# A change to a kernel

A Trainium2 kernel in raw Bass. Each change is traced through the code before it is run; then its result is given, and at the end why.

## The inputs

From the reference program:

~~~python
D_MODEL = 1024
BATCH = 1
SEQ = 256
DEPTH = 1
N_MOD = 6
EPS = 1e-6
GM_CHUNK = 128
GM_HEAD = 128
GM_GROUPS = D_MODEL // GM_HEAD
GM_WIDTH = GM_GROUPS * GM_HEAD
SSM_INNER = 2 * D_MODEL
SSM_HEAD_DIM = 64
SSM_HEADS = SSM_INNER // SSM_HEAD_DIM
SSM_GROUPS = 8
SSM_STATE = 128
SSM_CONV = 4
SSM_CHUNK = 128
CONV_DIM = SSM_INNER + 2 * SSM_GROUPS * SSM_STATE
D_FF = 4 * D_MODEL
IN_SIZES = (GM_WIDTH, GM_WIDTH, SSM_INNER, CONV_DIM, SSM_HEADS, D_MODEL, D_MODEL)
IN_WIDTH = sum(IN_SIZES)
DEPTH_2 = 2
N_MIXERS = 3
D_FF_2 = 2816
LN_EPS = 1e-5
DEEPNORM_ALPHA = (2 * DEPTH_2) ** 0.25
DEEPNORM_BETA = (8 * DEPTH_2) ** -0.25
A_HEADS = 8
A_HEAD_DIM = D_MODEL // A_HEADS
MOBA_BLOCK = 256
MOBA_TOPK = 3
MOBA_Q_CHUNK = 32
REL_BUCKETS = 32
REL_MAX_EXACT = REL_BUCKETS // 2
REL_MAX_DIST = 128
POOL_WINDOWS = (2, 4, 8, 16)
POOL_GROUP = D_MODEL // len(POOL_WINDOWS)
C_HEADS = 4
C_HEAD_DIM = D_MODEL // C_HEADS
C_CONV = 4
C_CHUNK = 64
_drawn_inputs = setup_inputs
def setup_inputs(seed=0):
    out = dict(first_inputs(seed))
    for name, value in second_inputs(seed + 1).items():
        if name != "x":
            out[name + "_2"] = value
    return out
def setup_inputs(seed=0):
    import zlib
    import numpy as np
    out = dict(_drawn_inputs(seed))
    spreads = {}
    factors = {'b_mod': 3.4,
     'gm_norm_w': 22.004,
     'gm_bs': 4.761,
     'conv_b': 8.0,
     'd_skip': 6.682,
     'ssm_norm_w': 6.571,
     'rel_bias_2': 4.799}
    for name, (base, spread) in spreads.items():
        noise = np.random.default_rng([zlib.crc32(name.encode()), seed]).standard_normal(out[name].shape)
        drawn = base * np.exp(spread * noise) if base else spread * noise
        out[name] = jnp.asarray(drawn.astype(out[name].dtype))
    for name, factor in factors.items():
        out[name] = (out[name] * factor).astype(out[name].dtype)
    return out
~~~

## The kernel

This version passes the check below. Parts that the changes do not touch are left out, as marked.

~~~python
import concourse.bass as bass
from concourse import mybir
from contextlib import ExitStack
F32 = mybir.dt.float32
F32R = mybir.dt.float32r
ACT = mybir.ActivationFunctionType
ALU = mybir.AluOpType
AX = mybir.AxisListType
P = 128
T = 256
TT = T // P
D = 1024
KD = D // P
# ... lines 14 to 19 left out
LN_EPS = 1e-5
# ... lines 21 to 82 left out
COUNTED = {
    "activated": ("relu2", "glu"),
    "operand": ("relu2", "glu"),
# ... lines 86 to 90 left out
def before(sem, stage):
    mixed = 4 if sem == "operand" else 0
# ... lines 93 to 100 left out
    for stage, g, p in DENSE:
# ... lines 102 to 129 left out
def two_blocks(nc, panels, x_in, c_in, cols_in, heads_in, ws_in, bs_in, wdt_in, rel_in, onehot_in, inv_in,
               skew, out):
    ctx = ExitStack()
    with ctx:
# ... lines 134 to 141 left out
        part = sb("part", [P, 2, T])
# ... lines 143 to 226 left out
        banks = ctx.enter_context(nc.psum_tensor("banks", [P, 2 * BANKS, CHUNK], F32))
# ... lines 228 to 237 left out
        vec_step = sem("vec_step")
        S = {n: sem(n) for n in (
            "x_loaded params_loaded c_loaded late_loaded consts_ready c_silu c_zero "
            "v_folded x_folded rel_hi rel_split v_log mod_used mod_summed mod_rowed mod_turned mod_taken ws_loaded dt_got silu_done mix_sum "
            "norm_whole stat_log mean_sum x_early squares stat_sums stat_var stat_root stat_mean norm_part norm_centred norm_y norm_hi norm_lo norm_x "
            "ident_r_ready "
            "sgu_vn sgu_vt sgu_vcopy sgu_mix sgu_y sgu_hi sgu_lo ws_masked "
            "wdt_hi wdt_lo dt_raw dt_y dt_exp dt_one dt_ln dt_ea dt_a pick_set bs_clear bs_rounded bs_split y_log cum_done cum_got cum_hi cum_lo "
            "cb_done cb_copied xt_done xdt_done row_done exp_done never_set m_done y_done y_skip "
            "y_gated y_sq y_sums y_var y_root y_f y_hi y_lo "
# ... lines 248 to 254 stand in the diff
        ev8 = ev[:, :, :, :].rearrange("p a b t -> p (a b) t")
        def mod_bank(j):
            k = MOD_ORDER.index(j)
            return MOD_AT[k % 2 if k < 4 else 0]
        def decay(n):
            flat = ev[:, :, :, :].rearrange("p a b t -> p (a b t)")
            return flat[:, n % 2 * 6 * P:(n % 2 + 1) * 6 * P]
        def mod_rows(j):
            k = MOD_ORDER.index(j)
            if k == len(MOD_ORDER) - 1:
                return part[:, :, :].rearrange("p a t -> p (a t)")
# ... lines 266 to 268 left out
        def stat_bank(stage):
            if stage in ("x", "v"):
                return {"x": 4, "v": 7}[stage]
            return BANKS * ((FIRST_GROUP[INDEX[stage] + 1] - 1) % 2)
# ... lines 273 to 324 left out
        def run(eng, s, split, take_up):
            kb, n, kind = STAGES[s][1:4]
            if kb == 8:
                def body(g, u, turn):
                    split(*ahead(s, g, u, turn, 0))
# ... lines 330 to 332 left out
                    elif last:
                        split(*ahead(s, g, u, turn, 1), halves=(0,))
                        take_up(s, g, (FIRST_GROUP[s] + u) % 2)
                        split(*ahead(s, g, u, turn, 1), halves=(1,))
                    else:
                        split(*ahead(s, g, u, turn, 1))
# ... lines 339 to 341 left out
            for q in range(FIRST_PANEL[s], FIRST_PANEL[s + 1]):
# ... lines 343 to 345 left out
                if a < PANELS and not alone:
                    split(a, a % RAW, a % SPLIT, raw_turn(a), halves=(0,) if last else (0, 1))
# ... lines 348 to 350 left out
                if a < PANELS and last and not alone:
                    split(a, a % RAW, a % SPLIT, raw_turn(a), halves=(1,))
        def split_after(split, stage_name, half):
            q = FIRST_PANEL[INDEX[stage_name] + 1] - 1 + SPLIT
            if q < PANELS:
                split(q, *raw_place(q), halves=(half,))
        @block.sync
        def _(sp):
            sp.dma_start(c_f[:, :], c_in).then_inc(S["c_loaded"], 16)
            sp.dma_start(rel[0:32, :], rel_in).then_inc(S["rel_loaded"], 16)
            sp.dma_start(onehot[:, :], onehot_in).then_inc(S["rel_loaded"], 16)
            sp.dma_start(cols[:, :], cols_in).then_inc(S["params_loaded"], 16)
            sp.dma_start(xb, x_in).then_inc(S["x_loaded"], 16)
            for r in range(RAW):
                sp.dma_start(raw[:, r, :], panels[r]).then_inc(loaded[r], 16)
            for q in range(RAW, len(PLAN) + RAW):
                name, g, p = PLAN[q - RAW]
                if name == "mod" and MOD_ORDER.index(g) < ROWS:
                    sp.wait_ge(S["mod_used"], 2 * MOD_ORDER.index(g) + p + 1)
                elif name == "mod":
                    sp.wait_ge(S["mod_summed"], 2 * (MOD_ORDER.index(g) - ROWS) + p + 1)
                else:
                    sp.wait_ge(panel_lo, 2 * (AT[name, g, p] + 1))
                sp.dma_start(raw[:, q % RAW, :], panels[q]).then_inc(loaded[q % RAW], 16)
            def refill(n, r):
                sp.wait_ge(panel_lo, 2 * (RAW * n + r - RAW - MODS + 1))
                sp.dma_start(raw[:, r, :], panels[RAW * n + r]).then_inc(loaded[r], 16)
            whole = PANELS + MODS
            with sp.Fori(len(PLAN) // RAW + 1, whole // RAW) as n:
                for r in range(RAW):
                    refill(n, r)
# ... lines 382 to 388 stand in the diff
        @block.gpsimd
        def _(pool):
            pool.memset(c_r[:, :, :], 0.0).then_inc(S["c_zero"], 1)
            pool.memset(ident[:, :], 0.0).then_inc(S["consts_ready"], 1)
            pool.memset(ones[:, :], 1.0).then_inc(S["consts_ready"], 1)
            pool.memset(mean_w[:, :], 1.0 / D).then_inc(S["consts_ready"], 1)
            pool.memset(gmean_w[:, :], 1.0 / T).then_inc(S["consts_ready"], 1)
            pool.memset(tri[:, :], 1.0).then_inc(S["consts_ready"], 1)
            pool.wait_ge(S["consts_ready"], 5)
            pool.affine_select(out=ident[:, :], in_=ident[:, :], compare_op=ALU.not_equal, fill=1.0,
                               base=0, pattern=[[-1, P]], channel_multiplier=1).then_inc(S["consts_ready"], 1)
# ... lines 400 to 420 left out
            pool.tensor_tensor(bs_r[32:33, :], bs[32:33, :], bs_r[32:33, :], ALU.subtract).then_inc(S["bs_split"], 1)
            pool.wait_ge(S["bs_split"], 1)
            pool.wait_ge(S["squares"], 2 * KD)
            pool.tensor_tensor(sq[:, 0:4, :], sq[:, 0:4, :], sq[:, 4:8, :], ALU.add).then_inc(S["v_folded"], 1)
            pool.wait_ge(S["v_folded"], 1)
            pool.tensor_tensor(sq[:, 0:2, :], sq[:, 0:2, :], sq[:, 2:4, :], ALU.add).then_inc(S["v_folded"], 1)
# ... lines 427 to 429 left out
            def y_lo(g):
                two = slice(2 * g, 2 * g + 2)
                pool.wait_ge(S["y_hi"], g + 1)
                pool.tensor_tensor(YB[:, two, 1, :], xbc[:, two, :], YB[:, two, 0, :], ALU.subtract)\
# ... lines 434 to 453 left out
            def add_first_group(n):
# ... lines 455 to 457 left out
                pool.wait_ge(S["squares"], KD * n + BANKS)
                pool.wait_ge(S["stat_sums"], n)
                total = part[:, :, :]
                for b in range(1, 5):
                    if b > 1:
                        pool.wait_ge(S["norm_part"], done + b - 1)
                    if b >= BANKS:
                        pool.wait_ge(S["squares"], KD * n + b + 1)
                    pool.tensor_tensor(total, XS[:, 0, :, :] if b == 1 else total, XS[:, b, :, :], ALU.add)\
                        .then_inc(S["norm_part"], 1)
            pool.wait_ge(half_used, 2 * FIRST_PANEL[INDEX["ff1"]])
            pool.dma_start(inv[:, :, :], inv_in).then_inc(S["inv_loaded"], 16)
            add_first_group(3)
            for i in range(6):
                if NORMED[i + 2] in SUMMED_AHEAD:
                    add_first_group(4 + i)
                if NORMED[i + 2] == "down2":
                    pool.wait_ge(half_used, 2 * FIRST_PANEL[INDEX["pool_in"]])
                    pool.memset(pu[:, :, 0:PAD], 0.0).then_inc(S["pads_clear"], 1)
                    pool.memset(pw[:, :, 0:PAD], 0.0).then_inc(S["pads_clear"], 1)
                if i < 5:
                    pool.wait_ge(S["norm_lo"], KD * (4 + i))
                for m in range(KD if i < 5 else 0):
# ... lines 481 to 486 stand in the diff
                         blocks=range(BANKS)):
                def product(b, c):
                    acc = banks[:, BANKS * group_u + b, 0:T]
                    at = c * CHUNK + b * P
                    kk = k + c - chunks[0]
                    if ready is not None and b == 0:
                        ready(kk + 1)
                    pe.matmul(acc, w_lo[:, panel_slot, at:at + P], operand[:, kk, 0, :],
                              start=starts and c == chunks[0], stop=False)
                    pe.matmul(acc, w_hi[:, panel_slot, at:at + P], operand[:, kk, 1, :], start=False, stop=False)
                    return pe.matmul(acc, w_hi[:, panel_slot, at:at + P], operand[:, kk, 0, :],
                                     start=False, stop=stops and c == chunks[-1])
                def whole_block(c):
# ... lines 500 to 502 left out
                    for acc, at in accs:
                        pe.matmul(acc, w_lo[:, panel_slot, at:at + P], operand[:, kk, 0, :],
                                  start=starts and c == chunks[0], stop=False)
                        pe.matmul(acc, w_hi[:, panel_slot, at:at + P], operand[:, kk, 0, :], start=False, stop=False)
                    ready(kk + 1)
                    for acc, at in accs:
                        last = pe.matmul(acc, w_hi[:, panel_slot, at:at + P], operand[:, kk, 1, :], start=False,
                                         stop=stops and c == chunks[-1])
                    return last
                if each is not None:
                    pe.wait_ge(panel_lo, 2 * q + 1)
                    for b in blocks:
                        for c in range(4):
# ... lines 516 to 520 left out
                            elif c == 3:
# ... lines 522 to 540 left out
            def stage_k8(name, operand, ready=None, rounded=None):
                s = INDEX[name]
                def body(g, u, turn):
                    for p in range(2):
# ... lines 545 to 547 left out
                        if name == "pool_in" and g == 1 and p == 1:
                            products((FIRST_GROUP[s] + u) % 2, FIRST_PANEL[s] + 3, split_slot(s, u, p), operand, 4, False, True,
                                     each=S["pool_block"], blocks=POOL_BLOCKS)
                            continue
                        products((FIRST_GROUP[s] + u) % 2, FIRST_PANEL[s] + 2 * g + p, split_slot(s, u, p), operand, 4 * p,
# ... lines 553 to 568 left out
            def operand_of(name, blocks):
                return lambda k: pe.wait_ge(operand_lo, before("operand", INDEX[name]) + -(-k // blocks))
            def stage_long(name, operand, kb, ready):
                s = INDEX[name]
                for q in range(panels_of(STAGES[s])):
# ... lines 574 to 576 left out
                    for g, chunks in parts.items():
# ... lines 578 to 582 left out
                        products((FIRST_GROUP[s] + g) % 2, FIRST_PANEL[s] + q, (FIRST_PANEL[s] + q) % SPLIT, operand, k,
                                 k == 0, k + len(chunks) == kb, chunks=chunks,
                                 each=bank_done if k + len(chunks) == kb and by_bank(s, g) else None)
            def plan_half(q, half, operand, ready=None):
# ... lines 587 to 589 left out
                for h, bank in enumerate(PLAN_BANKS[stage, g]):
# ... lines 591 to 593 left out
                    for b in (2 * h, 2 * h + 1):
                        acc = banks[:, bank, b % 2 * T:b % 2 * T + T]
                        for c in (2 * half, 2 * half + 1):
# ... lines 597 to 600 left out
                            pe.matmul(acc, w_lo[:, q % SPLIT, at:at + P], operand[:, k, 0, :],
                                      start=p == 0 and c == 0 and b % 2 == 0, stop=False)
                            pe.matmul(acc, w_hi[:, q % SPLIT, at:at + P], operand[:, k, 1, :], start=False, stop=False)
                            last = pe.matmul(acc, w_hi[:, q % SPLIT, at:at + P], operand[:, k, 0, :], start=False,
# ... lines 605 to 629 left out
            def stats(n, mean, stage=None):
                b = stat_bank(stage)
                if stage in NORMED:
# ... lines 633 to 635 left out
                    def whole(at, i, start):
                        pe.wait_ge(S["norm_whole"], k + 1)
                        return pe.matmul(at, mean_w[:, :], part[:, i, :], start=start, stop=i == 0 and not start)
                    pe.wait_ge(bank_x, (BANKS - 1) * (k + 1))
                    if mean:
                        if not late:
                            whole(mean_at, 0, True)
                        pe.matmul(mean_at, mean_w[:, :], xb[:, KD - 2, :], start=late, stop=False)
                        pe.wait_ge(taken, FIRST_GROUP[INDEX[stage] + 1])
                        last = pe.matmul(mean_at, mean_w[:, :], xb[:, KD - 1, :], start=False, stop=not late)
                        if not late:
                            last.then_inc(S["mean_sum"], 1)
                    if not late:
                        whole(square_at, 1, True)
                    pe.wait_ge(S["squares"], KD * n + KD - 1)
                    pe.matmul(square_at, mean_w[:, :], sq[:, KD - 2, :], start=late, stop=False)
                    if late:
                        whole(mean_at, 0, False).then_inc(S["mean_sum"], 1)
                        whole(square_at, 1, False)
                    pe.wait_ge(S["squares"], KD * (n + 1))
# ... lines 656 to 664 left out
            def busy_border(stage):
                k, bank = NORMED.index(stage) + 1, stat_bank(stage) + 3
# ... lines 667 to 671 left out
                pe.wait_ge(S["norm_y"], KD * k + 1)
# ... lines 673 to 958 left out
            for n in range(2):
                pe.wait_ge(panel_lo, 2 * POOLED + n + 1)
                pe.wait_ge(taken, FIRST_GROUP[s] - 1 + n)
                pe.wait_ge(S["pool_lo"], n + 1)
                for b in POOL_BLOCKS if n else range(BANKS):
                    m = BANKS * (1 - n) + b
                    if n and b == 0:
                        pe.wait_ge(S["pool_lo"], 3)
# ... lines 967 to 975 left out
            def pool_ready(k):
# ... lines 977 to 979 left out
                else:
                    pe.wait_ge(S["pool_y_lo"], (BANKS - 1) * n + b + 1)
# ... lines 982 to 987 left out
        def _(act):
            def split(q, r, sl, turn, behind=None, halves=(0, 1)):
                for half in halves:
                    if half == 0:
                        act.wait_ge(loaded[r], 16 * turn + 16)
                    need(act, half_used, 2 * (q - SPLIT if behind is None else behind) + half + 1)
                    w = slice(half * PANEL // 2, (half + 1) * PANEL // 2)
                    act.activation(w_hi[:, sl, w], raw[:, r, w], ACT.Copy).then_inc(panel_hi, 1)
            def square(s, g, b):
# ... lines 997 to 1000 left out
                act.activation(sq[:, BANKS * g + b, :], xb[:, BANKS * g + b, :], ACT.Square).then_inc(S["squares"], 1)
# ... lines 1002 to 1005 left out
            def stage(name, post):
                run(act, INDEX[name], split, post)
            def nothing(s, g, G):
                pass
            def round_into(dest, blocks=BANKS):
                view = dest[:, :, 0, :].rearrange("p (g b) t -> p g b t", b=blocks)
                def post(s, g, G):
                    act.wait_ge(taken, FIRST_GROUP[s] + g + 1)
                    act.activation(view[:, g, :, :], ev[:, G, 0:blocks, :], ACT.Copy).then_inc(operand_hi, 1)
                return post
            def glu_post(s, g, G):
                need(act, operand_lo, before("operand", s) + g - 1)
# ... lines 1018 to 1020 left out
            def relu2_post(s, g, G):
                need(act, operand_lo, before("operand", s) + g - 1)
# ... lines 1023 to 1025 left out
            def squares_post(s, g, G):
                if by_bank(s, g):
                    act.preload_act_table_set("natural_log_exp_and_others")
                    for b in range(BANKS):
                        if b == BANKS - 1 and STAGES[s][0] in SUMMED_AHEAD:
                            split_after(split, STAGES[s][0], 0)
                        square(s, g, b)
                    return
                act.wait_ge(taken, FIRST_GROUP[s] + g + 1)
                act.activation(by_group(sq)[:, g, :, :], by_group(xb)[:, g, :, :], ACT.Square)\
                    .then_inc(S["squares"], BANKS)
            act.wait_ge(S["tiny_set"], 1)
            def load_table(func):
                act.activation(tiny[:, 1:2], tiny[:, 0:1], func).then_inc(act_step, 1)
            def root(n):
# ... lines 1041 to 1050 stand in the diff
                act.activation(st[:, 1, :], st[:, 1, :], ACT.Ln).then_inc(S["stat_log"], 1)
                act.wait_ge(S["stat_log"], n - 1)
                act.activation(st[:, 2, :], st[:, 1, :], ACT.Exp, scale=-0.5).then_inc(S["stat_root"], 1)
            def norm_rounded(k, src, bias, stage_name):
                for m in range(KD):
                    act.wait_ge(S["norm_y"], KD * k + m + 1)
                    if bias is None:
                        ins = act.activation(H[:, m, 0, :], src[:, m, :], ACT.Copy)
                    else:
                        ins = act.activation(H[:, m, 0, :], src[:, m, :], ACT.Identity, bias=bias[:, m:m + 1])
                    ins.then_inc(S["norm_hi"], 1)
                    if m == 3:
                        split_after(split, stage_name, 1)
# ... lines 1064 to 1067 left out
            for h in range(0, HEADS, 2):
                act.wait_ge(S["rev_done"], h + 1)
                act.activation(rev[:, h, :], banks[:, 1, :], ACT.Copy).then_inc(S["rev_copied"], 1)
            act.wait_ge(S["x_loaded"], 16)
            for half in range(2):
                act.activation(by_group(sq)[:, half, :, :], by_group(xb)[:, half, :, :], ACT.Square)\
                    .then_inc(S["squares"], BANKS)
# ... lines 1075 to 1077 left out
            act.activation(ident_r[:, :], ident[:, :], ACT.Copy).then_inc(S["ident_r_ready"], 1)
            act.wait_ge(S["late_loaded"], 32)
            act.activation(wdt_r[:, :, 0, :], wdt[:, :, :], ACT.Copy).then_inc(S["wdt_hi"], 1)
            def split_half(q, half):
                split(q, *raw_place(q), halves=(half,))
            def x_rounded(blocks):
                for m in blocks:
                    act.wait_ge(S["norm_y"], m + 1)
                    act.activation(H[:, m, 0, :], ev8[:, m, :], ACT.Identity, bias=mod[:, m:m + 1])\
# ... lines 1087 to 1101 left out
            def evict(dest, func, stage, g, h, scale=1.0):
                bank_ready(stage, g, h)
                at = BANKS * g + 2 * h
                act.activation(dest[:, at:at + 2, :].rearrange("p b t -> p (b t)"), banks[:, PLAN_BANKS[stage, g][h], :],
                               func, scale=scale).then_inc(half_taken[stage], 1)
            def v_squares(g, h):
                act.wait_ge(half_taken["v"], taken_count("v", g, h))
                at = BANKS * g + 2 * h
                act.activation(sq[:, at:at + 2, :], v_t[:, at:at + 2, :], ACT.Square).then_inc(S["squares"], 2)
            def first_taps(g, h):
# ... lines 1112 to 1114 left out
                for b in (2 * h, 2 * h + 1):
                    m = BANKS * g + b
                    w, c0 = COLS["conv_w"] + CONV * m + CONV - 1, COLS["conv_b"] + m
                    act.activation(ev[:, n % 2, b, :], banks[:, PLAN_BANKS["xbc", g][h], b % 2 * T:b % 2 * T + T],
                                   ACT.Identity, bias=cols[:, c0:c0 + 1], scale=cols[:, w:w + 1])\
# ... lines 1120 to 1126 left out
            def copy_turned(j):
                act.wait_ge(S["sgu_vt"], j + 1)
                act.activation(v_nat[:, 2 * j:2 * j + 2, :, :].rearrange("p m t d -> p (m t d)"),
                               banks[:, 5 + j % 3, :], ACT.Copy).then_inc(S["sgu_vcopy"], 1)
            def sgu_rounded(j):
                act.wait_ge(S["sgu_y"], j + 1)
                act.activation(YA[:, 2 * j:2 * j + 2, 0, :], u_t[:, 2 * j:2 * j + 2, :], ACT.Copy).then_inc(S["sgu_hi"], 1)
# ... lines 1134 to 1146 left out
            for q in range(AT["u", 0, 0], FILL):
# ... lines 1148 to 1155 left out
                if after == ("z", 2, 1):
                    act.wait_ge(S["cum_done"], 1)
                    act.activation(cum_r[:, :], banks[0:64, 6, 0:3 * P], ACT.Copy).then_inc(S["cum_hi"], 1)
# ... lines 1159 to 1187 left out
            def cb_copy(g):
# ... lines 1189 to 1191 left out
                act.activation(cb[:, g % 2, :], banks[:, 3, 0:3 * P], ACT.Copy).then_inc(S["cb_copied"], 1)
            def decays(n):
# ... lines 1194 to 1196 left out
                for r in range(2):
                    h = 2 * n + r
                    for t, (at, size) in enumerate(((0, T), (T, P))):
                        act.activation(decay(n)[:, 3 * P * r + at:3 * P * r + at + size],
                                       banks[:, 5 + r, at:at + size], ACT.Exp,
                                       bias=dtv[:, 4, t, h:h + 1]).then_inc(S["exp_done"], 1)
# ... lines 1203 to 1216 left out
            def y_hi(g):
                act.wait_ge(S["y_f"], 2 * (g + 1))
                act.activation(YB[:, 2 * g:2 * g + 2, 0, :], xbc[:, 2 * g:2 * g + 2, :], ACT.Copy).then_inc(S["y_hi"], 1)
# ... lines 1220 to 1243 left out
            for q in range(AT["branch_ssm", 0, 0], len(DENSE)):
# ... lines 1245 to 1248 left out
                for half in range(2):
                    if p == 3:
                        view = MX[:, BANKS * g + 2 * half:BANKS * g + 2 * half + 2, 0, :]
                        act.wait_ge(S["mix_sum"], 2 * g + half + 1)
                        act.activation(view, ev8[:, BANKS * g + 2 * half:BANKS * g + 2 * half + 2, :], ACT.Copy, scale=0.5)\
                            .then_inc(operand_hi, 1)
                if n == 1:
                    y_roots(7, 1)
                if n < 4:
                    y_hi(4 + n)
            stage("out", squares_post)
            border_root(2, False, "out")
            norm_rounded(1, ev8, mod[:, 24:32], "out")
            stage("ff1", relu2_post)
            stage("ff2", squares_post)
            border_root(3, False, "ff2")
# ... lines 1265 to 1276 stand in the diff
                norms[0] += 1
            def feed_forward(i, last=False):
                load_table(ACT.Silu)
                stage(f"gu{i}", glu_post)
                stage(f"down{i}", squares_post)
                layer_norm(f"down{i}", last)
            feed_forward(0)
            stage("qk", nothing)
            def exps(h):
                act.wait_ge(S["s_max"], h + 1)
                pr = probs[:, h % 4, :]
                act.activation(pr[:, 0:P], pr[:, 0:P], ACT.Exp, bias=sm[:, h, 2:3], accum_out=sm[:, h, 4:5])\
                    .then_inc(S["p_exp"], 1)
                act.activation(pr[:, P:3 * P], pr[:, P:3 * P], ACT.Exp, bias=sm[:, h, 3:4], accum_out=sm[:, h, 5:6])\
                    .then_inc(S["p_exp"], 1)
            def probs_turned(h):
# ... lines 1293 to 1295 left out
                act.activation(probs_t[:, h % 4, :], banks[:, NEAR + 2, 0:3 * P], ACT.Copy).then_inc(S["pt_copied"], 1)
            def head_rounded(h):
                act.wait_ge(S["o_done"], h + 1)
                act.activation(AO[:, h, 0, :], banks[:, head_bank(h), 0:T], ACT.Copy).then_inc(S["o_hi"], 1)
            for i in range(14):
                q, half = att_half(i)
                split(q + SPLIT, *raw_place(q + SPLIT), halves=(half,))
                for h in HEADS_SCORED.get(i - 1, ()):
                    exps(h)
                if i in (3, 7):
                    for t in range(TT):
                        act.activation(v_tok[:, t, i // 4 * CHUNK:i // 4 * CHUNK + CHUNK], banks[:, value_bank(i // 4, t), :],
                                       ACT.Copy).then_inc(S["v_copied"], 1)
# ... lines 1309 to 1312 left out
            for b in range(BANKS):
# ... lines 1314 to 1317 left out
                act.activation(sq[:, b, :], xb[:, b, :], ACT.Square).then_inc(S["squares"], 1)
# ... lines 1319 to 1322 left out
            def split_ahead(p, halves=(0, 1)):
                q = FIRST_PANEL[INDEX["pool_in"]] + p
                split(q, *raw_place(q), halves=halves)
            def pool_kept():
                s = INDEX["pool_in"]
                products_done(s, 0)
                act.activation(pu[:, BANKS:KD, PAD:], group_banks(FIRST_GROUP[s] % 2), ACT.Copy).then_inc(taken, 1)
            def pool_pair_kept(w):
                s = INDEX["pool_in"]
                if w:
                    act.wait_ge(S["pool_block"], 2)
# ... lines 1334 to 1336 left out
                act.activation(pu[:, 2 * w:2 * w + 2, PAD:], banks[:, bank:bank + 2, 0:T], ACT.Copy)\
                    .then_inc(S["pool_kept"] if w else taken, 1)
            def pool_rounded(n):
                b = (slice(BANKS, KD), slice(2, 4), slice(0, 2))[n]
                act.wait_ge(S["pool_f"], n + 1)
                act.activation(PG[:, b, 0, :], pooled[:, b, :], ACT.Copy).then_inc(S["pool_hi"], 1)
            def pool_scaled(n):
                act.wait_ge(half_used, 2 * POOLED + n + 1)
                for b in range(BANKS):
                    at = COLS["pool_scale"] + BANKS * (1 - n) + b
                    act.activation(H[:, BANKS * n + b, 0, :], banks[:, pool_bank(n, b), 0:T], ACT.Copy,
                                   scale=cols[:, at:at + 1]).then_inc(S["pool_y_hi"], 1)
            split_ahead(2)
            split_ahead(3, (0,))
            pool_kept()
# ... lines 1352 to 1368 left out
        def _(vec):
# ... lines 1370 to 1377 left out
            def split(q, r, sl, turn, behind=None, halves=(0, 1)):
                for half in halves:
                    w = slice(half * PANEL // 2, (half + 1) * PANEL // 2)
                    vec.wait_ge(panel_hi, 2 * q + half + 1)
                    vec.tensor_tensor(w_lo[:, sl, w], raw[:, r, w], w_hi[:, sl, w], ALU.subtract).then_inc(panel_lo, 1)
            def split_half(q, half):
                split(q, *raw_place(q), halves=(half,))
# ... lines 1385 to 1395 left out
            def stage(name, post):
                def take_up(s, g, G):
                    post(s, g, G)
                run(vec, INDEX[name], split, take_up)
            def nothing(s, g, G):
                pass
            def keep_post(dest):
                def post(s, g, G):
                    products_done(s, g)
                    vec.tensor_copy(by_group(dest[:, :, :])[:, g, :, :], group_banks(G)).then_inc(taken, 1)
                return post
            def lo_into(dest, blocks=BANKS):
                view = dest.rearrange("p (g b) a t -> p g b a t", b=blocks)
                def post(s, g, G):
                    vec.wait_ge(operand_hi, before("operand", s) + g + 1)
                    vec.tensor_tensor(view[:, g, :, 1, :], ev[:, G, 0:blocks, :], view[:, g, :, 0, :], ALU.subtract)\
# ... lines 1412 to 1423 left out
            def deep_x(m, e):
                return vec.scalar_tensor_tensor(xb[:, m, :], xb[:, m, :], ALPHA, e, ALU.mult, ALU.add)
            def gated_x(col):
                def new_x(m, e):
                    return vec.scalar_tensor_tensor(xb[:, m, :], e, mod[:, col + m:col + m + 1], xb[:, m, :],
                                                    ALU.mult, ALU.add)
                return new_x
            def add_block(name, m):
                k = NORMED.index(name)
                vec.wait_ge(S["squares"], KD * (k + 2) + m + 1)
                if m == 1:
                    vec.wait_ge(S["stat_sums"], k + 2)
                ins = vec.tensor_tensor(part[:, :, :], XS[:, 0, :, :] if m == 1 else part[:, :, :], XS[:, m, :, :], ALU.add)
# ... lines 1437 to 1450 left out
            def split_but_last(name):
                def split_some(q, *place, halves=(0, 1)):
                    split(q, *place, halves=(0,) if q == FIRST_PANEL[INDEX[name] + 1] else halves)
                return split_some
            def stage_x(name, new_x, biased=0):
                def take_up(s, g, G):
                    if biased:
                        vec.wait_ge(S["norm_x"], KD * biased)
                    if by_bank(s, g):
                        last_group(name, g, G, new_x)
                        if name in SUMMED_AHEAD:
                            split_after(split, name, 0)
                        else:
                            split_half(FIRST_PANEL[s + 1], 1)
                        return
                    products_done(s, g)
                    for b in range(BANKS):
                        last = new_x(BANKS * g + b, banks[:, BANKS * G + b, 0:T])
                    last.then_inc(taken, 1)
                    if name not in SUMMED_AHEAD:
                        for m in (1, 2, 3):
                            add_block(name, m)
                run(vec, INDEX[name], split if name in SUMMED_AHEAD else split_but_last(name), take_up)
            def centred(stage, m):
                vec.tensor_tensor(xb[:, m, :], xb[:, m, :], banks[:, stat_bank(stage), 0:T], ALU.subtract)\
                    .then_inc(S["norm_centred"], 1)
            def variance(n, mean, eps, stage=None):
                if mean:
                    vec.wait_ge(S["stat_mean"], n - 3)
                    centred(stage, 0)
                vec.wait_ge(S["stat_sums"], n + 1)
                b = stat_bank(stage)
                if mean:
                    step(vec.scalar_tensor_tensor(st[:, 1, :], banks[:, b + 1, 0:T], eps, st[:, 3, :], ALU.add, ALU.subtract))
                    vec.tensor_scalar(st[:, 1, :], st[:, 1, :], eps, None, ALU.max).then_inc(S["stat_var"], 1)
                elif stage in NORMED:
                    vec.tensor_scalar(st[:, 1, :], banks[:, b + 1, 0:T], eps, None, ALU.add).then_inc(S["stat_var"], 1)
                else:
                    vec.tensor_scalar(st[:, 1, :], banks[:, b, T:2 * T], eps, None, ALU.add).then_inc(S["stat_var"], 1)
            def inverse_root(n):
                vec.wait_ge(S["stat_root"], n + 1)
# ... lines 1492 to 1498 stand in the diff
                def lo(m):
                    vec.wait_ge(S["norm_hi"], KD * k + m + 1)
                    if bias is None:
                        ins = vec.tensor_tensor(H[:, m, 1, :], dest[:, m, :], H[:, m, 0, :], ALU.subtract)
                    else:
                        ins = vec.scalar_tensor_tensor(H[:, m, 1, :], dest[:, m, :], bias[:, m:m + 1], H[:, m, 0, :],
                                                       ALU.add, ALU.subtract)
                    ins.then_inc(S["norm_lo"], 1)
                if mean:
                    centred(stage_name, 1)
                    centred(stage_name, 2)
                vec.wait_ge(S["stat_root"], k + 2)
                for m in range(KD + 1):
                    if m == 5 or m == 3 and stage_name not in SUMMED_AHEAD:
# ... lines 1513 to 1524 stand in the diff
            def mod_sums(j, p):
                q, k = PLAN.index(("mod", j, p)), MOD_ORDER.index(j)
                if p == 0 and k >= 4:
                    vec.wait_ge(S["mod_turned"], k - 3)
                vec.wait_ge(loaded[q % RAW], 16 * (q // RAW) + 16)
                to = mod_rows(j)
                for c in range(4):
                    weights, by = raw[:, q % RAW, c * CHUNK:c * CHUNK + CHUNK], c_r[:, 4 * p + c, 0:1]
                    if c == 0 and p == 0:
                        step(vec.tensor_scalar(to, weights, by, None, ALU.mult))
                    elif c < 3:
                        step(vec.scalar_tensor_tensor(to, weights, by, to, ALU.mult, ALU.add))
                    else:
                        vec.scalar_tensor_tensor(to, weights, by, to, ALU.mult, ALU.add).then_inc(S["mod_summed"], 1)
                vec.wait_ge(S["mod_summed"], 2 * (k - ROWS) + p + 1)
            def mod_column(j):
                at = 4 * j
                to, bias = mod[:, at:at + 4], cols[:, COLS["b_mod"] + at:COLS["b_mod"] + at + 4]
                vec.wait_ge(S["mod_turned"], MOD_ORDER.index(j) + 1)
                if j in (2, 3, 8, 9):
                    ins = vec.scalar_tensor_tensor(to, banks[:, mod_bank(j), 0:4], 1.0, bias, ALU.add, ALU.add)
                else:
                    ins = vec.tensor_tensor(to, banks[:, mod_bank(j), 0:4], bias, ALU.add)
                ins.then_inc(S["mod_taken"], 1)
            def x_scaled(m):
                vec.scalar_tensor_tensor(ev8[:, m, :], xb[:, m, :], mod[:, KD + m:KD + m + 1], st[:, 2, :], ALU.mult,
                                         ALU.mult).then_inc(S["norm_y"], 1)
            def x_rest(b):
                vec.wait_ge(S["norm_hi"], b + 1)
                vec.scalar_tensor_tensor(H[:, b, 1, :], ev8[:, b, :], mod[:, b:b + 1], H[:, b, 0, :], ALU.add,
                                         ALU.subtract).then_inc(S["norm_lo"], 1)
# ... lines 1556 to 1567 left out
            vec.tensor_tensor(rel_r[:, 1, :], rel[:, :], rel_r[:, 0, :], ALU.subtract).then_inc(S["rel_split"], 1)
# ... lines 1569 to 1571 left out
            vec.wait_ge(S["squares"], KD)
            step(vec.tensor_tensor(sq[:, 0:4, :], sq[:, 0:4, :], sq[:, 4:8, :], ALU.add))
            vec.tensor_tensor(sq[:, 0:2, :], sq[:, 0:2, :], sq[:, 2:4, :], ALU.add).then_inc(S["x_folded"], 1)
            vec.wait_ge(S["params_loaded"], 16)
            mod_rowed(2)
            variance(0, False, EPS, "x")
# ... lines 1578 to 1593 left out
            vec.tensor_scalar(never[:, :], tri[:, :], -1.0, -MASKED, ALU.add, ALU.mult).then_inc(S["never_set"], 1)
            vec.tensor_tensor(pick_r[:, :], ident[0:64, 0:32], ident[0:64, 32:64], ALU.add).then_inc(S["pick_set"], 1)
            vec.wait_ge(S["wdt_hi"], 1)
            vec.tensor_tensor(wdt_r[:, :, 1, :], wdt[:, :, :], wdt_r[:, :, 0, :], ALU.subtract).then_inc(S["wdt_lo"], 1)
# ... lines 1598 to 1610 left out
            def dt_argument():
# ... lines 1612 to 1614 left out
                step(vec.tensor_tensor(y_v, raw_dt[:, :, 0, :], scratch, ALU.add))
                step(vec.tensor_tensor(y_v, y_v, heads[:, 0, :].unsqueeze(1).to_broadcast([P, TT, 32]), ALU.add))
# ... lines 1617 to 1619 left out
            def dt_plus_one():
                vec.wait_ge(S["dt_exp"], 1)
                vec.tensor_scalar(scratch, scratch, 1.0, None, ALU.add).then_inc(S["dt_one"], 1)
            def dt_and_a():
                vec.wait_ge(S["dt_ln"], 1)
                step(vec.scalar_tensor_tensor(dt_v, y_v, 0.0, scratch, ALU.max, ALU.add))
# ... lines 1626 to 1628 left out
            def running_sums():
# ... lines 1630 to 1633 left out
                vec.tensor_tensor(cum_r[32:64, :], banks[32:64, 6, 0:3 * P], cum_r[32:64, :], ALU.subtract)\
# ... lines 1635 to 1646 left out
            def sgu_rest(j):
                two = slice(2 * j, 2 * j + 2)
                vec.wait_ge(S["sgu_hi"], j + 1)
                vec.tensor_tensor(YA[:, two, 1, :], u_t[:, two, :], YA[:, two, 0, :], ALU.subtract).then_inc(S["sgu_lo"], 1)
            def other_taps(g, h):
                n = GROUP_ORDER["xbc"].index(g)
                bank = PLAN_BANKS["xbc", g][h]
                for tap in range(CONV - 2, -1, -1):
# ... lines 1655 to 1659 left out
                    for b in (2 * h, 2 * h + 1):
                        w = COLS["conv_w"] + CONV * (BANKS * g + b) + tap
                        last = vec.scalar_tensor_tensor(ev[:, n % 2, b, back:T], banks[:, bank, b % 2 * T:b % 2 * T + T - back],
                                                        cols[:, w:w + 1], ev[:, n % 2, b, back:T], ALU.mult, ALU.add)
                    last.then_inc(S["conv_tap"] if tap else half_taken["xbc"], 1)
            turned = 4
            for q in range(AT["u", 0, 0], FILL):
# ... lines 1667 to 1686 left out
                if after == ("u", 1, 0):
                    variance(1, False, EPS, "v")
# ... lines 1689 to 1712 left out
            def skip(m):
                at = COLS["d_skip"] + m
                vec.wait_ge(S["y_done"], m + 1)
                vec.scalar_tensor_tensor(xbc[:, m, :], xbc[:, m, :], cols[:, at:at + 1], banks[:, 7, 0:T],
                                         ALU.mult, ALU.add).then_inc(S["y_skip"], 1)
            def y_variance(g):
# ... lines 1719 to 1721 left out
                vec.tensor_scalar(st[:, g % 4, :], banks[:, 3, 0:T], EPS, None, ALU.add).then_inc(S["y_var"], 1)
# ... lines 1723 to 1735 left out
            def gate_times(g, h):
# ... lines 1737 to 1739 left out
                vec.scalar_tensor_tensor(gate_a[:, two, :], gate_a[:, two, :], 1.0, half_banks("branch_gm", g, h),
                                         ALU.add, ALU.mult).then_inc(half_taken["branch_gm"], 1)
            def mixed(g, h):
# ... lines 1743 to 1745 left out
                vec.scalar_tensor_tensor(ev8[:, two, :], gate_b[:, two, :], 1.0, half_banks("branch_ssm", g, h),
                                         ALU.add, ALU.mult).then_inc(half_taken["branch_ssm"], 1)
                vec.wait_ge(half_taken["branch_ssm"], 2 * g + h + 1)
                vec.tensor_tensor(ev8[:, two, :], ev8[:, two, :], gate_a[:, two, :], ALU.add).then_inc(S["mix_sum"], 1)
            def mixed_rest(g, h):
                two = slice(BANKS * g + 2 * h, BANKS * g + 2 * h + 2)
                vec.wait_ge(operand_hi, 2 * g + h + 1)
                vec.scalar_tensor_tensor(MX[:, two, 1, :], ev8[:, two, :], 0.5, MX[:, two, 0, :], ALU.mult, ALU.subtract)\
# ... lines 1754 to 1786 left out
                    for half in range(2):
                        split_half(q + SPLIT, half)
                        mixed_rest(g, half)
            stage_x("out", gated_x(16))
            variance(2, False, EPS, "out")
            apply_norm(1, ev8, mod[:, 32:40], mod[:, 24:32], "out")
            stage("ff1", relu2_post)
            stage_x("ff2", gated_x(40))
            variance(3, False, EPS, "ff2")
            apply_norm(2, xb, cols[:, COLS["final"]:COLS["final"] + KD], None, "ff2")
            norms = [3]
            def layer_norm(stage_name, i, last=False):
                k = norms[0]
                at = KD * i
                variance(k + 1, True, LN_EPS, stage_name)
                apply_norm(k, xb, cols[:, COLS["ln_g"] + at:COLS["ln_g"] + at + KD],
                           cols[:, COLS["ln_b"] + at:COLS["ln_b"] + at + KD], stage_name, True, not last)
                norms[0] += 1
            def feed_forward(i, ln, last=False):
                stage(f"gu{i}", glu_post)
                stage_x(f"down{i}", deep_x, norms[0] - 3)
                layer_norm(f"down{i}", ln, last)
            feed_forward(0, 0)
            stage("qk", keep_post(qk))
            vec.wait_ge(S["near_loaded"], 16 * HEADS)
            def biased_scores(h):
                vec.wait_ge(S["s_done"], h + 1)
                if h >= 4:
                    vec.wait_ge(S["pt_done"], h - 3)
                b, pr = banks[:, score_bank(h), :], probs[:, h % 4, :]
                vec.scalar_tensor_tensor(pr[:, 0:P], b[:, 0:P], SCALE, near[:, h, P:T], ALU.mult, ALU.add)\
                    .then_inc(S["s_biased"], 1)
                vec.scalar_tensor_tensor(pr[:, P:3 * P], b[:, P:3 * P], SCALE, near[:, h, :], ALU.mult, ALU.add)\
# ... lines 1820 to 1831 left out
            def head_rest(h):
                vec.wait_ge(S["o_hi"], h + 1)
                vec.tensor_tensor(AO[:, h, 1, :], banks[:, head_bank(h), 0:T], AO[:, h, 0, :], ALU.subtract)\
                    .then_inc(S["o_lo"], 1)
            for i in range(12):
                q, half = att_half(i)
                split(q + SPLIT, *raw_place(q + SPLIT), halves=(half,))
# ... lines 1839 to 1844 left out
            vec.wait_ge(S["norm_x"], KD * (norms[0] - 3))
# ... lines 1846 to 1854 left out
            def split_ahead(p, halves=(0, 1)):
                q = FIRST_PANEL[INDEX["pool_in"]] + p
                split(q, *raw_place(q), halves=halves)
            def doubled(w, first, last):
# ... lines 1859 to 1864 left out
                step(vec.tensor_tensor(here[:, :, PAD:], there[:, :, PAD:], there[:, :, PAD - reach:PAD + T - reach], ALU.add))
            def pool_means(*pairs):
                edge = max(WINDOWS)
                vec.wait_ge(S["inv_loaded"], 16)
                for w in pairs:
# ... lines 1870 to 1872 left out
                    step(vec.scalar_tensor_tensor(pooled[:, b, edge:T], sums[:, :, edge:T], 1.0 / WINDOWS[w],
                                                  pu[:, b, PAD + edge:], ALU.mult, ALU.subtract))
                b = slice(2 * pairs[0], 2 * pairs[-1] + 2)
                vec.tensor_tensor(pooled[:, b, 0:edge], pooled[:, b, 0:edge], pu[:, b, PAD:PAD + edge], ALU.subtract)\
                    .then_inc(S["pool_f"], 1)
            def pool_rest(n):
                b = (slice(BANKS, KD), slice(2, 4), slice(0, 2))[n]
                vec.wait_ge(S["pool_hi"], n + 1)
                vec.tensor_tensor(PG[:, b, 1, :], pooled[:, b, :], PG[:, b, 0, :], ALU.subtract).then_inc(S["pool_lo"], 1)
            def pool_scaled(n):
                for b in range(BANKS):
                    at = COLS["pool_scale"] + BANKS * (1 - n) + b
                    vec.wait_ge(S["pool_y_hi"], BANKS * n + b + 1)
                    vec.scalar_tensor_tensor(H[:, BANKS * n + b, 1, :], banks[:, pool_bank(n, b), 0:T], cols[:, at:at + 1],
                                             H[:, BANKS * n + b, 0, :], ALU.mult, ALU.subtract)\
                        .then_inc(taken if b == BANKS - 1 else S["pool_y_lo"], 1)
# ... lines 1889 to 1891 left out
            vec.wait_ge(S["pads_clear"], 2)
# ... lines 1893 to 1900 left out
            vec.wait_ge(S["pool_kept"], 1)
# ... lines 1902 to 1915 left out
            stage_x("pool_out", deep_x, norms[0] - 3)
            layer_norm("pool_out", 4)
            feed_forward(3, 5, last=True)
def kernel(**inputs):
# ... lines 1920 to 1930 left out
    u, v, z, xbc, dt, ga, gb = np.split(w_in, np.cumsum([D, D, 2 * D, 4 * D, SSM_HEADS, D])[:], axis=1)
# ... lines 1932 to 1987 left out
~~~

## The check

Each version is built for the chip and then run in the instruction-level simulator with its race detector on. The run must end, and the outputs must be finite and agree with the reference within bounds. A version can fail by a data race, a semaphore race, a deadlock, NaN or inf, wrong values, a read of memory that it has not written, or a refusal by the build. The simulator fills memory that was never written with NaN and refuses most reads of bytes that still belong to an earlier tile.

## Change 1, to the kernel above

~~~diff
--- before.py
+++ after.py
@@ -248,7 +248,7 @@
             "rel_loaded rel_masked rev_done rev_copied rev_other rev_stored near_loaded "
             "conv_first conv_tap tiny_set v_copied s_done s_biased s_max p_exp p_norm "
             "pt_done pt_copied o_done o_hi o_lo "
-            "pool_hi pool_lo pool_f pads_clear pool_block pool_kept pool_y_hi pool_y_lo inv_loaded x_stored").split()}
+            "pool_hi pool_lo pool_f pads_clear pool_block pool_kept pool_y_hi pool_y_lo inv_loaded x_stored mean_kept far_centred out_far").split()}
         block = ctx.enter_context(nc.Block())
         xb = XS[:, :, 0, :]
         sq = XS[:, :, 1, :]
@@ -382,7 +382,10 @@
             for q in range(whole // RAW * RAW, whole):
                 refill(q // RAW, q % RAW)
             for g in range(4):
-                sp.wait_ge(S["norm_x"], KD * 5 + 2 * (g + 1))
+                if g < 3:
+                    sp.wait_ge(S["norm_x"], KD * 5 + 2 * (g + 1))
+                else:
+                    sp.wait_ge(S["out_far"], 2)
                 two = slice(2 * g, 2 * g + 2)
                 sp.dma_start(out[:, two, :], xb[:, two, :]).then_inc(S["x_stored"], 16)
             sp.wait_ge(S["x_stored"], 64)
@@ -481,6 +484,11 @@
                     at = COLS["ln_b"] + KD * i + m
                     pool.tensor_scalar(xb[:, m, :], xb[:, m, :], cols[:, at:at + 1], None, ALU.add)\
                         .then_inc(S["norm_x"], 1)
+            pool.wait_ge(S["mean_kept"], 1)
+            pool.wait_ge(S["mean_sum"], 6)
+            pool.wait_ge(S["squares"], KD * 10)
+            for m in range(3, KD):
+                pool.tensor_tensor(xb[:, m, :], xb[:, m, :], part[:, 0, :], ALU.subtract).then_inc(S["far_centred"], 1)
         @block.tensor
         def _(pe):
             def products(group_u, q, panel_slot, operand, k, starts, stops, chunks=range(4), ready=None, rounded=None, each=None,
@@ -1041,10 +1049,12 @@
                 load_table(ACT.Sqrt)
                 act.wait_ge(S["stat_var"], n + 1)
                 act.activation(st[:, 1, :], st[:, 1, :], ACT.Sqrt).then_inc(S["stat_root"], 1)
-            def border_root(n, mean, stage_name):
+            def border_root(n, mean, stage_name, last=False):
                 if mean:
                     act.wait_ge(S["mean_sum"], n - 3)
                     act.activation(st[:, 3, :], banks[:, stat_bank(stage_name), 0:T], ACT.Square).then_inc(S["stat_mean"], 1)
+                if last:
+                    act.activation(part[:, 0, :], banks[:, stat_bank(stage_name), 0:T], ACT.Copy).then_inc(S["mean_kept"], 1)
                 if stage_name not in SUMMED_AHEAD:
                     split_after(split, stage_name, 0)
                 act.wait_ge(S["stat_var"], n + 1)
@@ -1265,12 +1275,12 @@
             norm_rounded(2, xb, None, "ff2")
             norms = [3]
             def layer_norm(stage_name, last=False):
-                border_root(norms[0] + 1, True, stage_name)
+                border_root(norms[0] + 1, True, stage_name, last)
                 at = COLS["ln_b"] + KD * (norms[0] - 3)
                 if not last:
                     norm_rounded(norms[0], xb, cols[:, at:at + KD], stage_name)
                 else:
-                    for m in range(KD):
+                    for m in range(KD - 2):
                         act.wait_ge(S["norm_y"], KD * norms[0] + m + 1)
                         act.activation(xb[:, m, :], xb[:, m, :], ACT.Identity, bias=cols[:, at + m:at + m + 1])\
                             .then_inc(S["norm_x"], 1)
@@ -1492,7 +1502,9 @@
                 step(vec.reciprocal(st[:, 2, :], st[:, 1, :]))
             def apply_norm(k, dest, scale, bias, stage_name, mean=False, operand=True):
                 def scaled(m):
-                    if mean:
+                    if mean and not operand and m >= 3:
+                        vec.wait_ge(S["far_centred"], m - 2)
+                    elif mean:
                         vec.wait_ge(S["norm_centred"], KD * (k - 3) + m + 1)
                     vec.scalar_tensor_tensor(dest[:, m, :], xb[:, m, :], scale[:, m:m + 1], st[:, 2, :], ALU.mult,
                                              ALU.mult).then_inc(S["norm_y"], 1)
@@ -1513,12 +1525,17 @@
                         split_after(split, stage_name, m // 2 - 1)
                     if m < KD:
                         scaled(m)
-                    if mean and m + 3 < KD:
+                    if mean and operand and m + 3 < KD:
                         centred(stage_name, m + 3)
                     if m == 0 and operand:
                         lo(0)
                     if m > 1 and operand:
                         lo(m - 1)
+                if not operand:
+                    for m in (KD - 2, KD - 1):
+                        vec.wait_ge(S["norm_y"], KD * k + m + 1)
+                        vec.tensor_scalar(dest[:, m, :], dest[:, m, :], bias[:, m:m + 1], None, ALU.add)\
+                            .then_inc(S["out_far"], 1)
             def mod_rowed(j):
                 vec.wait_ge(S["mod_used"], 2 * MOD_ORDER.index(j) + 2)
                 vec.tensor_copy(mod_rows(j), banks[:, mod_bank(j), :]).then_inc(S["mod_rowed"], 1)
~~~

### Trace

1. The hunks, in order.
- Semaphores `mean_kept`, `far_centred` and `out_far` are added.
- SP: store g=3 (blocks 6, 7) waits on `out_far >= 2` in place of `norm_x >= 48`.
- Pool: after its loop it waits on `mean_kept >= 1`, `mean_sum >= 6` and `squares >= 80`, then computes `xb[:, m, :] -= part[:, 0, :]` for m = 3..7, each raising `far_centred`.
- ACT `border_root(last)`: copies `banks[:, stat_bank, 0:T]` into `part[:, 0, :]` and raises `mean_kept`.
- ACT `layer_norm`: passes `last`; the final bias loop covers m = 0..5 only.
- DVE `scaled`: in the last norm, m >= 3 waits on `far_centred >= m - 2`.
- DVE `apply_norm`: `centred(m + 3)` is dropped in the last norm, and DVE adds the bias to blocks 6 and 7, raising `out_far`.

2. Indices of the last norm. `norms` starts at 3 and six layer norms run, so k = 3..8. The last has k = 8 and n = 9. ACT waits `mean_sum >= n - 3 = 6`, the same value Pool uses. PE's last statistic waits `squares >= KD * (n + 1) = 80`, again Pool's value. Both thresholds are the final totals, so no other increment can stand in for them.

3. Legality. Pool's operands `xb` and `part` come from `sb(...)`, so no PSUM is touched from GpSimd. Both are [128, 256] from partition 0. The ACT copy reads PSUM and writes SBUF, which is allowed. The DVE `tensor_scalar` takes `bias[:, m:m + 1]` from `cols[:, COLS["ln_b"] + at: ...]`, which is passed also when `operand` is false. No memory is allocated. Three semaphores are added; the total cannot be formed from the printed lines.

4. ACT write of `part[:, 0, :]` against earlier readers. PE reads it in `whole(mean_at, 0, ...)`. In the not-late branch that matmul precedes `last.then_inc(S["mean_sum"], 1)`; in the late branch it carries the increment itself. The Trainium skill, "TensorE: Matmul & The Clock Gate", states that matmuls start and end in program order, so `mean_sum >= 6` covers the read. Earlier writers of `part` (Pool's `add_first_group` and DVE's `add_block` among them) come before `pe.wait_ge(S["norm_whole"], k + 1)`; the increments of `norm_whole` are left out. `part[:, 1, :]`, which PE may still read for the squares, is a disjoint range. This write is ordered.

5. Pool's in-place write of `xb[3..7]` against earlier accesses. ACT squares read them: closed by `squares >= 80`. PE reads `xb[:, KD - 2, :]` and `xb[:, KD - 1, :]` before the `mean_sum` increment: closed by `mean_sum >= 6`. The folding reads of `XS[:, m, :, :]` lie before `norm_whole`, hence before `mean_sum`. DVE's `new_x` writes lie before the squares. The five Pool instructions write disjoint blocks and share only a read of `part[:, 0, :]`, which `mean_kept` orders.

6. The consumers. `scaled(0..2)` waits `norm_centred >= 41, 42, 43`, supplied by `centred(0)`, `centred(1)` and `centred(2)`. `scaled(3)` waits `far_centred >= 1`, `scaled(5)` waits 3 and `scaled(7)` waits 5; Pool supplies exactly five. `norm_centred` now ends at 43, and no printed line waits for more. `norm_y` still reaches 72. DVE's bias loop waits 71 and 72 on its own writes, which gives the same-engine semaphore.

7. The stores. Pool adds 40 to `norm_x` and ACT now adds 6, for a total of 46. SP waits 42, 44 and 46 for g = 0, 1, 2, and `out_far >= 2` for g = 3. The removed ACT trips took only the `norm_y` waits 71 and 72 with them, which DVE now holds. The other `norm_x` waits printed are at most `KD * 5 = 40`.

8. Deadlock? `mean_kept` needs `mean_sum`, which needs `norm_whole`. Pool's `add_first_group(9)`, if it runs, precedes the new block in Pool's stream. `squares >= 80` is raised by `stage("down3", squares_post)` ahead of `layer_norm` on ACT. Nothing that ACT or PE needs depends on `far_centred`. No cycle forms.

9. Values. Pool subtracts an fp32 copy of the mean that `centred` read from PSUM. The bias add on DVE equals ACT's Identity with bias. The arithmetic is unchanged.

10. The new ACT instruction and its neighbours. ACT's stream at n = 9 runs: `wait_ge(S["mean_sum"], 6)`, Square of `banks[:, b, 0:T]` raising `stat_mean` to 6, then the new Copy of `banks[:, b, 0:T]`, then `wait_ge(S["stat_var"], 10)`. DVE's stream runs: `vec.wait_ge(S["stat_mean"], n - 3)`, then `centred(stage, 0)`, which reads `banks[:, stat_bank(stage), 0:T]`. That is the same bank b on all 128 partitions.

11. Before the change ACT touched bank b once, and DVE's first read waited on that instruction's `stat_mean` increment. The two engines were thereby kept apart on that bank. The Copy now follows the increment that releases DVE.

12. Does any wait order the Copy against `centred(0)`? The only waiter on `mean_kept` is Pool. DVE reaches it indirectly through `far_centred`, first at `scaled(3)`, after all three reads. `centred(1)` and `centred(2)` follow `stat_sums` and `stat_var`, which come from PE and DVE and not from ACT's Copy; `stat_root` is waited only after them. In the other direction, the Copy is issued ahead of ACT's `stat_var` wait, so it does not follow `centred(0)`. Lines 1002 to 1005 and 1385 to 1395 are left out, but they lie outside this sequence; every line between the two accesses is printed.

13. Is read against read on one bank a fault? The Trainium skill, "PSUM — Partial Sum Buffer", states that two engines on the same bank and quadrant at once raise `PSUM_COLLISION`, that a ScalarE read with a VectorE read counts, and that colliding readers get wrong data. Both instructions become ready at the end of the Square: ACT has the Copy next in its queue, and DVE is released by `stat_mean`. The overlap is the expected schedule, and the missing order holds on every schedule.

14. Weighing. Counts, legality, SBUF hazards and values close in steps 2 to 9. One fault stands: ACT's Copy out of the statistics bank is unordered against DVE's `centred(stage, 0..2)` reads of that bank. The remaining doubt is whether the detector reports two reads on one bank; the passing code's `stat_mean` wait and the skill's rule point to a report. The forecast is a PSUM bank conflict in the last layer norm.

Verdict before the run: it fails with a data race (chance of passing: 30 in 100).

### Result

The version failed with a data race.

~~~text
PsumBankConflict: PSUM bank conflict (core 0): DVE READ(banks) and the earlier Activation READ(banks) both use PSUM bank 4, partitions 0-31, and nothing orders them: the earlier instruction is Activation instruction #977 and engine DVE is only synchronized with Activation instructions through #976.
Prior Instruction I-12659 : ACT Activation out=[dt.float32@part_set:[[512, 128], [1, 256]]] in=[dt.float32@banks_set+2048:[[4096, 128], [1, 256]], 0, 1, 0] func=ActivationFunctionType.Copy  update:S[mean_kept]++1
Current Instruction I-15102 : DVE TensorTensor wait:S[stat_mean]>=6 out=[dt.float32@XS_set:[[4096, 128], [1, 256]]] in=[dt.float32@XS_set:[[4096, 128], [1, 256]], dt.float32@banks_set+2048:[[4096, 128], [1, 256]]] op=AluOpType.subtract  update:S[norm_centred]++1
~~~

## Trying a fix

Steps 10 to 12 found it: #977 is the Copy raising `mean_kept`; #976, the last Activation instruction known to DVE, is the Square behind `stat_mean` 6. DVE's subtract is `centred`, on bank 4. Placing the Copy before the Square makes the existing wait cover both reads.

~~~diff
--- before.py
+++ after.py
@@ -1053,7 +1053,7 @@
                 if mean:
                     act.wait_ge(S["mean_sum"], n - 3)
+                    if last:
+                        act.activation(part[:, 0, :], banks[:, stat_bank(stage_name), 0:T], ACT.Copy).then_inc(S["mean_kept"], 1)
                     act.activation(st[:, 3, :], banks[:, stat_bank(stage_name), 0:T], ACT.Square).then_inc(S["stat_mean"], 1)
-                if last:
-                    act.activation(part[:, 0, :], banks[:, stat_bank(stage_name), 0:T], ACT.Copy).then_inc(S["mean_kept"], 1)
                 if stage_name not in SUMMED_AHEAD:
                     split_after(split, stage_name, 0)
~~~

The Copy still follows `mean_sum >= 6` and now precedes the increment on which DVE waits, so all three `centred` reads come after it. No count, semaphore or memory size changes. Pool can start earlier, but its waits on `mean_kept`, `mean_sum` and `squares` still cover its operands. The remaining risk is a second fault in the Pool subtraction or the final stores that the first report hid; the printed counts close there. Chance of passing: 88 in 100.

The patched version passed the check.

The pass confirms that with the Copy ahead of the Square, the `stat_mean` wait orders both ACT reads before DVE's. The far blocks stay centred on Pool and the bias of blocks 6 and 7 stays on DVE, so the patch cures the fault and takes nothing of the change back. It gives up only the freedom of the Copy to overlap the `centred` reads, and that missing order was the fault. The patched version was not run on a chip.

## Why change 1 failed

The rule is that two engines must be ordered on one bank and quadrant, reads against reads included. It comes from the Trainium skill, "PSUM — Partial Sum Buffer", and the message agrees with it.

Before the change, the Square was ACT's only printed access to that bank in `border_root`, and DVE waited on its increment before `centred(stage, 0)`.

A chip could be harmed too, where the two reads overlap (not run): that page reports `PSUM_COLLISION` and mostly wrong data for a ScalarE read overlapping a VectorE read.

The trace in hindsight. Steps 10 to 13 decided it: the Copy follows the increment that releases DVE, and no wait on `mean_kept` precedes `centred(stage, 0)`.

Step 8 has one false sentence, that nothing ACT needs depends on `far_centred`. ACT's final bias loop waits for `norm_y` at 68, 69 and 70, which `scaled(3)` to `scaled(5)` raise behind `far_centred`. Its conclusion that no cycle forms still holds, because on ACT the Copy and the squares that Pool waits for come before that loop.

The result settles the doubt of step 14: the detector reports two reads on one bank. Step 4 rested on left-out increments of `norm_whole`. Step 8 left open whether `add_first_group(9)` runs. The patched version keeps all those lines and passes, so neither point brought a fault in the simulator.

To carry over. When a change adds a ScalarE read of a PSUM bank that VectorE also reads, check whether it is issued after the instruction whose increment releases VectorE; if so, that wait does not cover it, and unless another wait orders the two reads, they conflict where they share a bank and a quadrant.
